# A change to a kernel

A Trainium2 kernel in raw Bass. Each change is traced through the code before it is run; then its result is given, and at the end why.

## The inputs

From the reference program:

~~~python
D_MODEL = 1024
BATCH = 1
SEQ = 256
DEPTH = 1
N_HEADS = 16
HEAD_DIM = 64
ATTN_WIDTH = N_HEADS * HEAD_DIM
KV_LATENT = 128
IDX_HEADS = 8
IDX_DIM = 64
TOPK_MAX = 256
Q_BLOCK = 128
RNN_WIDTH = 1024
RNN_BLOCKS = 16
RNN_BLOCK_DIM = RNN_WIDTH // RNN_BLOCKS
CONV_WIDTH = 4
LRU_C = 8.0
NORM_EPS = 1e-6
SPLITS = (ATTN_WIDTH, KV_LATENT, IDX_HEADS * IDX_DIM, IDX_DIM, IDX_HEADS, ATTN_WIDTH, RNN_WIDTH, RNN_WIDTH, 2 * D_MODEL)
IN_WIDTH = sum(SPLITS)
ROPE_THETA = 500000.0
MLA_HEADS = 8
MLA_NOPE = 64
MLA_ROPE = 32
MLA_V = 64
KV_LORA = 4 * MLA_V
Q_LORA = 3 * KV_LORA
ATTN_Q_BLOCK = 128
MOBA_HEADS = 8
MOBA_HD = 64
MOBA_ROT = MOBA_HD // 4
MOBA_BLOCK = 256
MOBA_TOPK = 3
MOBA_Q_CHUNK = 32
N_GROUPS = 4
EXPERTS_PER_GROUP = 8
N_EXPERTS = N_GROUPS * EXPERTS_PER_GROUP
EXPERT_TOPK = 2
EXPERT_FF = 256
EXPERT_BLOCK = 256
IN_WIDTH_2 = sum(IN_SPLITS)
_drawn_inputs = setup_inputs
def setup_inputs(seed=0):
    out = dict(first_inputs(seed))
    for name, value in second_inputs(seed + 1).items():
        if name != "x":
            out[name + "_2"] = value
    return out
def setup_inputs(seed=0):
    import zlib
    import numpy as np
    out = dict(_drawn_inputs(seed))
    spreads = {}
    factors = {'b_merge': 8.0,
     'kv_norm_gain': 8.0,
     'idx_ln_bias': 3.736,
     'conv_b': 2.815,
     'b_rg_a': 30.679,
     'b_rg_x': 8.0,
     'attn_norm_2': 7.525,
     'q_norm_2': 8.0,
     'kv_norm_2': 6.637,
     'b_router_group_2': 64.0,
     'final_norm_2': 21.599,
     'ffn_norm_2': 8.0,
     'b_router_expert_2': 21.76}
    for name, (base, spread) in spreads.items():
        noise = np.random.default_rng([zlib.crc32(name.encode()), seed]).standard_normal(out[name].shape)
        drawn = base * np.exp(spread * noise) if base else spread * noise
        out[name] = jnp.asarray(drawn.astype(out[name].dtype))
    for name, factor in factors.items():
        out[name] = (out[name] * factor).astype(out[name].dtype)
    return out
~~~

## The kernel

This version passes the check below. Parts that the changes do not touch are left out, as marked.

~~~python
import numpy as np
import concourse.bass as bass
from concourse import mybir
from contextlib import ExitStack
F32 = mybir.dt.float32
F32R = mybir.dt.float32r
I32 = mybir.dt.int32
U32 = mybir.dt.uint32
ACT = mybir.ActivationFunctionType
ALU = mybir.AluOpType
AX = mybir.AxisListType
P = 128
T = 256
NT = T // P
D = 1024
DC = D // P
EPS = 1e-6
BIG = 1e30
TAKEN = -3e38
H1, HD1, LAT = 16, 64, 128
IDXH, IDXD = 8, 64
# ... lines 22 to 24 left out
H2, HD2 = 8, 64
ROPE, MROT = 32, 16
QL, KL = 768, 256
QC, KC = QL // P, KL // P
MLA_SCALE = float((HD2 + ROPE) ** -0.5)
MOBA_SCALE = float(HD2 ** -0.5)
# ... lines 31 to 38 left out
CAUSAL = P + T
UNIT = 1024
RING = 6
DRING = 4
HI_UNITS = 2 * (RING - DRING)
PLAN = [
    ("ckv_kidx", [2], "dve"), ("qidx", [2, 4], "dve"), ("xrnn", [2, 4, 6, 8], "act"),
    ("q", [2, 4, 6, 8], "act"), ("gattn", [2, 4, 6, 8], "dve"), ("grnn", [2, 4, 6, 8], "dve"),
# ... lines 47 to 54 stand in the diff
_u = 0
for _name, _ends, _eng in PLAN:
    FILL0[_name], UNIT0[_name] = len(UNITS_AT), _u
    for _e in _ends:
        UNITS_AT.append(_u + _e)
# ... lines 60 to 65 left out
NORMS = [(8, D), (1, LAT), (1, 1), (8, D), (8, D), (6, QL), (2, KL), (8, D)]
N_X, N_CKV, N_KIDX, N_FIN1, N_ATT2, N_CQ, N_CKV2, N_FFN = range(8)
SQ0 = [sum((c + 1) // 2 for c, _ in NORMS[:k]) for k in range(9)]
NM0 = [sum(c for c, _ in NORMS[:k]) for k in range(9)]
# ... lines 70 to 86 left out
def build(nc, x_t, vecs, consts, w_widx, w_rg, w_uk, w_uv, w_kr, w_router, w_dense, w_expert, final_row, out):
    ctx = ExitStack()
    with ctx:
        def sb(name, shape, dt=F32):
            return ctx.enter_context(nc.sbuf_tensor(name, shape, dt))
        def sem(name):
            return ctx.enter_context(nc.semaphore(name))
# ... lines 94 to 100 left out
        hT = sb2("hT", [P, DC, T])
        scr = sb2("scr", [P, DC, T])
        widx_w = sb2("widx_w", [P, DC, IDXH])
        widx_hi = sb2("widx_hi", [P, DC, IDXH])
        wkr = sb2("wkr", [P, DC, 2 * ROPE])
# ... lines 106 to 108 left out
        xT = sb("xT", [P, DC, T])
        wrt = sb("wrt", [P, DC, NG + NE])
        wu = sb("wu", [P, 2 * UNIT])
        root = sb("root", [P, T])
        rinv = sb("rinv", [P, T])
        halfb = sb("halfb", [P, 32])
        both_gains = sb("both_gains", [P, 8])
        sp = sb("sp", [P, 10, 8])
# ... lines 117 to 119 left out
        small = sb2("small", [P, 5 * 1024])
        def at(region, off, *dims):
            n = 1
            for d in dims:
                n *= d
            v = region[:, off:off + n]
            if len(dims) == 2:
                v = v.rearrange("p (a b) -> p a b", a=dims[0])
            if len(dims) == 3:
                v = v.rearrange("p (a b c) -> p a b c", a=dims[0], b=dims[1])
            return v
        K = 1024
        wuk = at(wu, 0, H1 // 2, 2 * HD1)
        wuv = at(wu, K, H1, HD1)
        S = at(attn, 0, 2, CAUSAL)
# ... lines 135 to 146 left out
        u_hi, o_hi, m_hi = la, ra, ib
# ... lines 148 to 154 left out
        widx = at(small, 2 * K + 256, 2, IDXH)
# ... lines 156 to 161 left out
        cqT = at(big, 0, QC, T)
        ckT = at(big, 6 * 256, KC, T)
        qb = at(big, 2 * K, 4, T)
        kb = at(big, 3 * K, 4, T)
        vb = at(big, 4 * K, 2, 512)
        qh = at(big, 5 * K, H2, T)
        kh = at(big, 7 * K, H2, T)
        vh = at(big, 9 * K, 2, 512)
        tg2 = at(big, 10 * K, 16, T)
        oA = at(big, 14 * K, 4, T)
        oB = at(big, 15 * K, 4, T)
        cq_hi = at(big, 10 * K, QC, T)
        ck_hi = at(big, 11 * K + 512, KC, T)
        wkr_hi = at(big, 12 * K, DC, 2 * ROPE)
# ... lines 176 to 181 stand in the diff
        htok = at(big, 8 * K, NT, D)
        sw = at(big, 16 * K, 2, NT, P)
        actT = at(small, 0, 2, 2, 2 * WIN)
        swT = at(small, 256, 2, T)
        xe = at(small, 2 * K, 2, DC, P)
        y_out = at(small, 2 * K, NT, D)
        rlogT = at(small, 4 * K, T)
        ye = at(small, 4 * K, 2, 512)
        sel = at(cst, CST["sin_mla"] + T, 2, NT, P)
        last_gain = at(cst, CST["dist"], D)
        wide_ring = [wu[:], attn[:, 0:2 * UNIT], big[:, 4 * K:6 * K], big[:, 6 * K:8 * K],
# ... lines 193 to 195 left out
                     hT.rearrange("p c t -> p (c t)"), xT.rearrange("p c t -> p (c t)")]
        NSLOT = len(wide_ring)
        rt = at(small, K, 1024)
        def V(name, i=0, n=1):
            return vec[:, VEC[name] + i:VEC[name] + i + n]
        def C(name, n, i=0):
            return cst[:, CST[name] + i:CST[name] + i + n]
        ident, ones = C("ident", P), V("ones", 0, P)
        D0, D1, L0, L1, TB, QB, OB, UB = [ctx.enter_context(nc.psum_tensor(n, [P, 512], F32))
                                          for n in ("D0", "D1", "L0", "L1", "TB", "QB", "OB", "UB")]
        DB, LB = [D0, D1], [L0, L1]
        ACC = [[D0, D1], [TB, UB]]
# ... lines 208 to 214 stand in the diff
                                            "last_gain")}
        unit_done, panel_used = sem("unit_done"), sem("expert_panel_used")
        rel = {"act": sem("bank_released_by_act"), "dve": sem("bank_released_by_dve")}
        sq, ssq, rooted, rinvd, normed = [sem(n) for n in ("squared", "sumsq_ready", "rooted", "rinv_ready", "normed")]
        tanhd = sem("tanh_ready")
        vstep, astep = sem("vector_step"), sem("scalar_step")
        mean_ready, centered, kidx_ready, widx_mm, widx_ready = [sem(n) for n in (
            "mean_ready", "centered", "kidx_ready", "widx_matmul", "widx_ready")]
        idx_mm, idx_relu, idx_acc = sem("idx_scores"), sem("idx_relu"), sem("idx_accumulated")
        mask_ready = sem("mask_ready")
        padded, conv_done, gate_mm, gates, decay, sq_a, m_ready, rt_m, h_ready = [sem(n) for n in (
            "conv_padded", "conv_done", "rg_gates_matmul", "rg_gates_ready", "decay_ready", "decay_squared",
            "m_ready", "m_rooted", "gated_h_ready")]
        sp_step, sp_act, sp_ready = sem("softplus_step"), sem("softplus_act"), sem("softplus_ready")
        kk_mm, kk_ready = sem("keys_matmul"), sem("keys_ready")
        v1_mm, v1_ready = sem("values_matmul"), sem("values_ready")
        logits, biased, maxed, expd, probs = [sem(n) for n in ("logits", "biased", "maxed", "expd", "probs")]
        pt_mm, pt_ready, o_mm, o_ready = [sem(n) for n in ("probs_transposed", "pt_ready", "o_matmul", "o_ready")]
        mixed = sem("mixed_ready")
        kr_mm, kr_ready = sem("krope_matmul"), sem("krope_ready")
        swap_mm, rotated = sem("swap_matmul"), sem("moba_rotated")
        rlog_mm, rlog_kept, rlog, gate_neg, expg, topd, expt, onehot, cnt_mm, flagged = [
# ... lines 237 to 243 stand in the diff
            "slot_weights_t_ready")]
        gu_done, gate_t, silu_e, act_ready, at_mm, at_ready, y_mm, ye_ready, comb = [sem(n) for n in (
            "gate_up_done", "expert_gate_tanh", "expert_silu", "expert_act_ready", "act_transposed", "act_t_ready",
            "down_done", "down_kept", "experts_added")]
        x2_ready, x2_sq, x2_ms, x2_root, x2_inv, out_scaled = [sem(n) for n in (
            "layer_out_ready", "layer_out_squared", "layer_out_mean_square", "layer_out_root", "layer_out_inverse",
            "layer_out_scaled")]
        stored = sem("stored")
        def r32(ap):
            return bass.AP(rounded[ap.tensor.name], ap.offset, ap.ap)
# ... lines 254 to 257 left out
        def freed(eng, f):
            eng.wait_ge(rel[RELEASE[f]], RELEASED[f])
        def kept(eng, stage, i):
            freed(eng, FILL0[stage] + i)
        def filled(eng, stage, i):
            f = FILL0[stage] + i
            if eng is rounding["engine"]:
                rounding["advance"](UNITS_AT[f] + HI_UNITS)
            eng.wait_ge(unit_done, UNITS_AT[f])
            return DB[f % 2]
# ... lines 268 to 273 left out
        def x1_src(eng, stage):
            def src(c, w):
                kept(eng, stage, c // 2)
                return xT[:, c:c + w, :]
            return src
        block = ctx.enter_context(nc.Block())
        @block.sync
        def _(sp_):
            def panel(slot, src):
                return sp_.dma_start(ring[:, slot, :], src).then_inc(arrived[slot], 16)
# ... lines 284 to 288 left out
            sp_.dma_start(widx_w[:], w_widx.rearrange("p (c t) -> p c t", c=DC)).then_inc(s_in["widx"], 16)
# ... lines 290 to 295 left out
            sp_.dma_start(wkr[:], w_kr.rearrange("p (c t) -> p c t", c=DC)).then_inc(s_in["wkr"], 16)
            sp_.dma_start(wrt[:], w_router.rearrange("p (c t) -> p c t", c=DC)).then_inc(s_in["wrt"], 16)
            laps = DENSE_PANELS // DRING - 1
            with sp_.Fori(1, laps) as lap:
                for slot in range(DRING):
                    sp_.wait_ge(unit_done, lap * (2 * DRING) + (2 * slot + 2 - 2 * DRING))
# ... lines 302 to 305 left out
            def dense(p):
                sp_.wait_ge(unit_done, 2 * (p - DRING) + 2)
# ... lines 308 to 312 left out
            sp_.wait_ge(o_mm, H1 + 2 * H2)
# ... lines 314 to 321 left out
            sp_.wait_ge(unit_done, UNIT0["out2"])
# ... lines 323 to 344 left out
        def _(pe):
            mm = nc.tensor.matmul
            seen = [0]
            def unit(n):
                if n >= seen[0]:
                    pe.wait_ge(lo_ready, n + 1)
                    seen[0] = n + 1
                return hi_unit(n), dense_unit(n)
            def mm3(out_, w, x, ws, xs_, start, stop):
                for m, (i, j) in enumerate(((0, 0), (0, 1), (1, 0))):
                    last = mm(out_, r32(w[i][ws]), r32(x[j][xs_]), start=start and m == 0, stop=stop and m == 2)
                return last
            def open_bank(stage, i):
                f = FILL0[stage] + i
                if f >= 2:
                    freed(pe, f - 2)
                return DB[f % 2]
            def chunk(stage, c, src, kc=DC, split=None, per=2):
                bank = open_bank(stage, c // 2) if c % 2 == 0 else DB[(FILL0[stage] + c // 2) % 2]
                w = unit(UNIT0[stage] + c)
                dst = bank[:, (c % 2) * T:(c % 2 + 1) * T]
                if split is None:
                    for k in range(kc):
                        last = mm3(dst, w, src, np.s_[:, k * P:(k + 1) * P], np.s_[:, k, :], k == 0, k == kc - 1)
                else:
                    for k in range(kc):
                        if k % per == 0:
                            pe.wait_ge(hi_of[split], k // per + 1)
                        for i in range(2):
                            mm(dst, r32(w[i][:, k * P:(k + 1) * P]), r32(src[0][:, k, :]),
                               start=(k + i == 0), stop=False)
                    for k in range(kc):
                        if k % per == 0:
                            pe.wait_ge(lo_of[split], k // per + 1)
                        last = mm(dst, r32(w[0][:, k * P:(k + 1) * P]), r32(src[1][:, k, :]),
                                  start=False, stop=(k == kc - 1))
                last.then_inc(unit_done, 1)
            h2 = (scr, hT)
            def sumsq(n, lhs=None, src=scr):
                nch = NORMS[n][0]
                if n:
                    pe.wait_ge(rooted, n)
                for c in range(nch):
                    pe.wait_ge(sq, SQ0[n] + c // 2 + 1)
                    last = mm(UB[:, 0:T], ones if lhs is None else lhs, src[:, c, :],
                              start=(c == 0), stop=(c == nch - 1))
                last.then_inc(ssq, 1)
# ... lines 392 to 405 left out
            x0 = (x0_hi, x0_lo)
# ... lines 407 to 436 left out
            def rg_gates(c):
                pe.wait_ge(conv_done, c + 1)
                pe.wait_ge(idx_relu, IDXH)
                if c >= 2:
                    pe.wait_ge(gates, c - 1)
# ... lines 442 to 451 left out
            pe.wait_ge(normed, NM0[N_CKV] + 1)
# ... lines 453 to 459 left out
            def score_pair(a, q_of, k_of):
                pe.wait_ge(biased, a) if a else pe.wait_ge(gates, 8)
                for tt in range(NT):
                    c0, n = (0, P) if tt == 0 else (P, T)
                    for j in range(2):
                        last = mm(LB[j][:, c0:c0 + n], q_of(j, tt), k_of(j, n), start=True, stop=True)
                        if tt:
                            last.then_inc(logits, 1)
# ... lines 468 to 474 left out
            def pv_pair(a, v_of):
# ... lines 476 to 478 left out
                dst = [o_bank(a // 2)[HD1 * j:HD1 * (j + 1)] for j in range(2)]
# ... lines 480 to 495 left out
            def keys(m):
                if m:
                    pe.wait_ge(kk_ready, m)
                mm(QB[:, 0:T], wuk[:, m, :], cT, start=True, stop=True).then_inc(kk_mm, 1)
            keys(0)
            for m in range(H1 // 2 + 1):
                if m == H1 // 2:
                    pe.wait_ge(lo_of["u"], 4)
# ... lines 504 to 516 left out
                if m + 1 < H1 // 2:
                    keys(m + 1)
                fill()
            while rtodo:
                fill()
            for c in range(8):
# ... lines 523 to 549 stand in the diff
            for i in range(2):
                bank = open_bank("vb", i)
            vb_banks = [DB[(FILL0["vb"] + i) % 2] for i in range(2)]
            for k in range(DC):
                w = unit(UNIT0["vb"] + k // 2)
                for tt in range(NT):
                    last = mm3(vb_banks[tt][:, 0:512], h2, w, np.s_[:, k, tt * P:(tt + 1) * P],
# ... lines 557 to 571 stand in the diff
                for k in range(KC):
# ... lines 573 to 588 stand in the diff
                    for k in range(4):
                        last = mm3(bank[:, m * T:(m + 1) * T], w, src,
                                   np.s_[:, (m * 4 + k) * P:(m * 4 + k + 1) * P], np.s_[:, k, :], k == 0, k == 3)
                last.then_inc(unit_done, 1)
            moba_todo = list(range(4))
            def gate_fill():
                if todo:
                    chunk(*todo.pop(0), h2)
                else:
                    half_chunk("omoba", moba_todo.pop(0), (ob_hi, oB))
            for m in range(H2 + 1):
                a = H1 + 2 * m
# ... lines 601 to 616 stand in the diff
                    transposes(a - 2)
                gate_fill()
                if m:
                    transposes(a - 1)
                if m < H2:
                    gate_fill()
                if m:
                    h, v = (2 * m - 2) % H2, (vb if 2 * m - 2 < H2 else vh)
                    pe.wait_ge(rooted, N_CKV2 + 1)
                    pv_pair(a - 2, lambda j, s: v[:, s, (h + j) * HD2:(h + j + 1) * HD2])
            while moba_todo:
                gate_fill()
            pe.wait_ge(lo_of["oa"], 4)
# ... lines 630 to 635 left out
            for k in range(DC):
                pe.wait_ge(normed, NM0[N_FFN] + k + 1)
# ... lines 638 to 654 left out
            pe.wait_ge(pt_ready, H1 + 2 * H2)
            pe.wait_ge(rooted, N_FFN + 1)
# ... lines 657 to 665 left out
            mm(QB[:, 2 * NE:4 * NE], ones, A, start=True, stop=True).then_inc(cnt_mm, 1)
# ... lines 667 to 786 left out
        def _(act):
            A_ = nc.scalar.activation
            taken = [0]
            def advance(n):
                while taken[0] < min(n, DENSE_UNITS):
                    j = taken[0]
                    if j % 2 == 0:
                        act.wait_ge(arrived[(j // 2) % DRING], 16 * (j // 2 // DRING + 1))
                    if j >= HI_UNITS:
                        act.wait_ge(unit_done, j - HI_UNITS + 1)
                    A_(r32(hi_unit(j)), dense_unit(j), ACT.Copy).then_inc(hi_ready, 1)
                    taken[0] += 1
            rounding["engine"], rounding["advance"] = act, advance
            def round_pieces(name, full, hi, wait, pieces=4, per=2):
                for i in range(pieces):
                    wait(i)
                    A_(r32(hi[:, per * i:per * i + per, :]), full[:, per * i:per * i + per, :],
                       ACT.Copy).then_inc(hi_of[name], 1)
            def squares(n, src, dst=scr):
                nch = NORMS[n][0]
                if n and dst is scr:
                    act.wait_ge(ssq, n)
                for c in range(0, nch, 2):
                    w = min(2, nch - c)
                    A_(dst[:, c:c + w, :], src(c, w), ACT.Square).then_inc(sq, 1)
            def rootmean(n):
                act.wait_ge(ssq, n + 1)
                if n:
                    act.wait_ge(rinvd, n)
                act.wait_ge(vstep, 1)
                A_(root[:], UB[:, 0:T], ACT.Sqrt, bias=sp[:, 9, 0:1], scale=1.0 / NORMS[n][1]).then_inc(rooted, 1)
# ... lines 818 to 845 left out
            A_(widx, QB[:, 0:2 * IDXH].rearrange("p (a b) -> p a b", a=2), ACT.Copy,
               scale=float(IDXH ** -0.5)).then_inc(widx_ready, 1)
            def conv_in(i):
                bank = filled(act, "xrnn", i)
# ... lines 850 to 859 left out
            def q_in(i):
                bank = filled(act, "q", i)
                A_(qT[:, 2 * i:2 * i + 2, :], bank[:, :].rearrange("p (a b) -> p a b", a=2), ACT.Copy,
                   scale=float(HD1 ** -0.5)).then_inc(rel["act"], 1)
            def rg_tanh(c):
                act.wait_ge(gate_mm, c + 1)
                A_(ra[:, c, :], LB[c % 2][:, 0:T], ACT.Tanh, bias=halfb[:, 16 + c:17 + c], scale=0.5)
                A_(ib[:, c, :], LB[c % 2][:, T:2 * T], ACT.Tanh, bias=halfb[:, 24 + c:25 + c],
                   scale=0.5).then_inc(gates, 1)
# ... lines 869 to 883 left out
            act.wait_ge(gates, 8)
            act.wait_ge(sp_ready, 1)
            act.wait_ge(conv_done, 8)
            def decays(c0, c1):
                for c in range(c0, c1):
                    A_(la[:, c, :], ra[:, c, :], ACT.Exp, bias=sp[:, 8, c:c + 1], scale=sp[:, 8, c:c + 1]).then_inc(decay, 1)
                    act.wait_ge(decay, 2 * c + 1)
                    A_(ra[:, c, :], ra[:, c, :], ACT.Tanh, bias=sp[:, 7, c:c + 1], scale=sp[:, 7, c:c + 1]).then_inc(decay, 1)
                if c1 == 8:
                    for i in range(4):
                        A_(lru_m[:, 2 * i:2 * i + 2, :], la[:, 2 * i:2 * i + 2, :], ACT.Square).then_inc(sq_a, 1)
            def exps(a):
# ... lines 896 to 898 left out
                for tt in range(NT):
                    c0, n = (0, P) if tt == 0 else (P, T)
                    last = A_(E[:, a % 2, c0:c0 + n], S[:, a % 2, c0:c0 + n], ACT.Exp,
                              bias=stat[:, a % 2, 0, tt:tt + 1], accum_out=stat[:, a % 2, 1, tt:tt + 1])
                last.then_inc(expd, 1)
            def ptcopy(a):
# ... lines 905 to 907 left out
                A_(PT[:, a % 2, :], TB[:, 0:CAUSAL], ACT.Copy).then_inc(pt_ready, 1)
            def half_tanh(f, stage, i):
                bank = filled(act, stage, i)
                if f >= 2:
                    act.wait_ge(rel["dve"], f - 1)
                A_(th[:, f % 2, :], bank[:, :], ACT.Tanh, scale=0.5).then_inc(tanhd, 1)
            def merge_gate(i):
                bank = filled(act, "merge", i)
# ... lines 916 to 920 left out
                last.then_inc(rel["act"], 1)
            def keys_in(m):
# ... lines 923 to 925 left out
                A_(kk[:, m % 2, :], QB[:, 0:T], ACT.Copy).then_inc(kk_ready, 1)
# ... lines 927 to 932 left out
            for m in range(H1 // 2 + 1):
# ... lines 934 to 941 left out
                if m < H1 // 2:
                    exps(2 * m + 1)
                    side_gate(2 * m)
                if m + 1 < H1 // 2:
                    keys_in(m + 1)
                if m < H1 // 2:
                    side_gate(2 * m + 1)
                if m < 2:
                    decays(4 * m, 4 * m + 4)
                if m == 2:
                    act.wait_ge(m_ready, 1)
# ... lines 953 to 1000 stand in the diff
                        ptcopy(H1 + 2 * m - 2 + j)
                    if m < H2:
                        exps(H1 + 2 * m + j)
                if m < H2:
                    bank = filled(act, "gates", m)
                    A_(tg2[:, 2 * m:2 * m + 2, :], bank[:, :].rearrange("p (a b) -> p a b", a=2), ACT.Tanh,
                       scale=0.5).then_inc(rel["act"], 1)
            advance(UNITS_AT[FILL0["omla"] + 3] + HI_UNITS)
            round_pieces("m2", tg2, m2_hi, lambda i: act.wait_ge(mixed, 4 + i + 1))
            advance(DENSE_UNITS)
            squares(N_FFN, x1_src(act, "out2"))
            rootmean(N_FFN)
            for n in range(4):
                act.wait_ge(htok_mm, n + 1)
                A_(htok[:, n // 2, (n % 2) * 512:(n % 2 + 1) * 512], LB[n % 2][:, :], ACT.Copy).then_inc(htok_ready, 1)
            for tt in range(NT):
                act.wait_ge(gate_neg, 1)
                A_(rt[:, 392 + 4 * tt:396 + 4 * tt], OB[:, tt * P:tt * P + NG], ACT.Exp,
                   bias=rt[:, 384 + tt:385 + tt], accum_out=rt[:, 386 + tt:387 + tt]).then_inc(expg, 1)
# ... lines 1020 to 1022 left out
            def stage(g, half):
# ... lines 1024 to 1026 left out
                A_(xe[:, g % 2, 4 * half:4 * half + 4, :], X[:, :].rearrange("p (a b) -> p a b", a=4),
                   ACT.Copy).then_inc(xe_ready, 1)
            def sw_in(p):
# ... lines 1030 to 1032 left out
                A_(swT[:, p % 2, :], M[:, 0:T], ACT.Copy).then_inc(swt_ready, 1)
# ... lines 1034 to 1039 left out
            def layer_out():
                act.wait_ge(x2_ready, 1)
                for tt in range(NT):
# ... lines 1043 to 1047 left out
                    A_(stat[:, tt, 2, 0:1], stat[:, tt, 1, 0:1], ACT.Sqrt, bias=sp[:, 9, 0:1],
                       scale=1.0 / D).then_inc(x2_root, 1)
# ... lines 1050 to 1073 left out
            with act.Else():
                for p in range(PAIRS):
                    with act.Fori(0, WINDOWS) as j:
                        w = j + (p * WINDOWS + 1)
                        act.wait_ge(gathered, w + 2)
                        A_(xe[:, 0, :, 0:2 * WIN], X[:, :].rearrange("p (a b) -> p a b", a=DC), ACT.Copy).then_inc(xe_ready, 1)
                        act.wait_ge(swt_mm, w + 1)
                        A_(swT[:, 0, :], M[:, 0:T], ACT.Copy).then_inc(swt_ready, 1)
# ... lines 1082 to 1099 left out
        def _(dve):
            v = nc.vector
            count = [0]
            def step(ins):
                count[0] += 1
                ins.then_inc(vstep, 1)
                dve.wait_ge(vstep, count[0])
            def stt(out_, in0, scalar, in1, op0=ALU.mult, op1=ALU.mult):
                return v.scalar_tensor_tensor(out=out_, in0=in0, scalar=scalar, in1=in1, op0=op0, op1=op1)
# ... lines 1109 to 1125 left out
            def split(name, full, hi, i, per=1):
# ... lines 1127 to 1135 left out
            def scaled(stage, i, dst, scale):
                bank = filled(dve, stage, i)
# ... lines 1138 to 1147 left out
            step(v.tensor_tensor(both_gains[:], V("final_norm_gain", 0, 8), V("attn_norm_2", 0, 8), ALU.mult))
# ... lines 1149 to 1193 left out
            for c in range(8):
# ... lines 1195 to 1197 left out
                for t in (2, 1, 0):
                    ins = stt(u[:, c, :], xr[:, c, 1 + t:1 + t + T], V("conv_w", t * 8 + c), u[:, c, :],
# ... lines 1200 to 1202 left out
                ins.then_inc(conv_done, 1)
            def bias_max(a):
# ... lines 1205 to 1209 left out
                if kind == 0:
                    ins = stt(sa, Dm, float(2.0 ** (-8.0 * (a + 1) / H1)), LB[a % 2][:, 0:CAUSAL], ALU.mult, ALU.add)
                else:
                    ins = stt(sa, LB[a % 2][:, 0:CAUSAL], MOBA_SCALE if a < H1 + H2 else MLA_SCALE,
                              C("causal", CAUSAL), ALU.mult, ALU.add)
                ins.then_inc(biased, 1)
# ... lines 1216 to 1226 left out
            def silu2(f, stage, i, dst):
                bank = DB[(FILL0[stage] + i) % 2]
                dve.wait_ge(tanhd, f + 1)
                stt(dst[:, 2 * i:2 * i + 2, :], th[:, f % 2, :].rearrange("p (a b) -> p a b", a=2), 1.0,
                    bank[:, :].rearrange("p (a b) -> p a b", a=2), ALU.add, ALU.mult).then_inc(rel["dve"], 1)
            dve.wait_ge(mask_ready, 1)
            def lru(i):
                if i == 0:
                    dve.wait_ge(sq_a, 4)
                    stt(lru_m, lru_m, 1.0, ra, ALU.add, ALU.mult).then_inc(m_ready, 1)
# ... lines 1237 to 1245 left out
                elif i < 11:
                    c = 2 * (i - 7)
                    kept(dve, "grnn", i - 7)
                    stt(u[:, c:c + 2, :], u[:, c:c + 2, :], 0.5, sr[:, c:c + 2, :]).then_inc(h_ready, 1)
                    dve.wait_ge(h_ready, i - 6)
                    split("u", u, u_hi, i - 7, 2)
            def gated_out(n):
                dve.wait_ge(o_mm, 2 * n + 2)
                kept(dve, "gattn", n // 2)
                stt(oT[:, n, :], o_bank(n)[:, 0:T], 0.5, sg[:, n, :]).then_inc(o_ready, 1)
# ... lines 1256 to 1276 left out
            def proj_end(stage, i, gate, other=None):
                bank = filled(dve, stage, i)
                g = gate[:, 2 * i:2 * i + 2, :]
                stt(g, g, 1.0, bank[:, :].rearrange("p (a b) -> p a b", a=2), ALU.add,
                    ALU.mult).then_inc(rel["dve"], 1)
# ... lines 1282 to 1293 stand in the diff
            gated_out(7)
            split_out(7)
            for i in range(1, 4):
                proj_end("rproj", i, tm_r)
# ... lines 1298 to 1305 stand in the diff
            dve.wait_ge(rinvd, N_FIN1 + 1)
            dve.wait_ge(ssq, N_ATT2 + 1)
# ... lines 1308 to 1313 stand in the diff
            step(v.tensor_tensor(ss2, ss2, rinv[:], ALU.mult))
# ... lines 1315 to 1326 stand in the diff
            cosb = C("cos_moba", T).unsqueeze(1).to_broadcast([P, 2, T])
            sinb = C("sin_moba", T).unsqueeze(1).to_broadcast([P, 2, T])
            def rotate(i):
                x2 = (qb if i < 2 else kb)[:, (i % 2) * 2:(i % 2) * 2 + 2, :]
                r = rot[:, 0, :].rearrange("p (a b) -> p a b", a=2)
                dve.wait_ge(swap_mm, i + 1)
                step(v.tensor_tensor(r, LB[i % 2][:, :].rearrange("p (a b) -> p a b", a=2), sinb, ALU.mult))
                step(v.tensor_tensor(x2, x2, cosb, ALU.mult))
                v.tensor_tensor(x2, x2, r, ALU.add).then_inc(rotated, 1)
# ... lines 1336 to 1350 stand in the diff
                    kept(dve, "uq", i - 1)
                b3 = bank[:, :].rearrange("p (a b) -> p a b", a=2)
                h2 = slice(2 * i, 2 * i + 2)
                cosq = cst[64:96, CST["cos_mla"]:CST["cos_mla"] + T].unsqueeze(1).to_broadcast([32, 2, T])
                sinq = cst[96:128, CST["sin_mla"]:CST["sin_mla"] + T].unsqueeze(1).to_broadcast([32, 2, T])
                r = rot[64:96, :, :].rearrange("p r (a b) -> p r a b", a=2)
                v.tensor_copy(qh[0:64, h2, :], b3[0:64])
                step(v.tensor_tensor(r[:, 0], b3[64:96], cosq, ALU.mult))
                step(v.tensor_tensor(r[:, 1], b3[96:128], sinq, ALU.mult))
                v.tensor_tensor(qh[64:96, h2, :], r[:, 0], r[:, 1], ALU.add).then_inc(rel["dve"], 1)
            def head_out(n):
                dve.wait_ge(o_mm, H1 + 2 * n + 2)
                dst = oB if n < 4 else oA
                v.tensor_copy(dst[:, n % 4, :], o_bank(n)[:, 0:T]).then_inc(o_ready, 1)
# ... lines 1365 to 1380 left out
            kept(dve, "gates", 7)
            proj_end("omoba", 0, tg_b)
            head_out(7)
            proj_end("omoba", 1, tg_b)
            head_split(7)
            for i in range(2, 4):
                proj_end("omoba", i, tg_b)
# ... lines 1388 to 1394 stand in the diff
            v.memset(rt[:, 0:16], TAKEN).then_inc(padz, 1)
            norm(N_FFN, lambda c: xT[:, c, :], lambda c: hT[:, c, :], "ffn_norm_2")
            def pair(a, n):
                return rt[:, a:a + 2 * n].rearrange("p (a b) -> p a b", a=2)
            iota = C("iota", SLOTS)
# ... lines 1400 to 1409 left out
            v.tensor_scalar(rlogT[0:NG + NE, :], QB[0:NG + NE, 0:T], V("b_router")[0:NG + NE], None,
                            ALU.add).then_inc(rlog_kept, 1)
# ... lines 1412 to 1436 left out
            v.tensor_tensor(pair(320, NE), OH[:, :, 0, :], OH[:, :, 1, :], ALU.add).then_inc(onehot, 1)
            v.tensor_scalar(negm, gtop[:, :, 0], -1.0, None, ALU.mult).then_inc(gate_neg, 1)
            v.tensor_tensor(diff, etop[:, :, 1], etop[:, :, 0], ALU.subtract).then_inc(topd, 1)
            dve.wait_ge(onehot, 1)
            v.tensor_scalar(rank, pair(320, NE), -1.0, BIG, ALU.add, ALU.mult).then_inc(vstep, 1)
# ... lines 1442 to 1531 left out
def chunks_of(w):
    k, m = w.shape
    return w.reshape(k // P, P, m // P, P).transpose(2, 1, 0, 3).reshape(m // P, P, k)
# ... lines 1535 to 1569 left out
    return np.ascontiguousarray(np.concatenate([c[n] for n in CST], 1).astype(f))
def pack(g):
# ... lines 1572 to 1575 left out
    cut = np.cumsum([0, QL, KL, ROPE, 512, 512, 512, D, D])
    cq, ck, kr, qb, kb, vb, gA, gB = [w2[:, a:b] for a, b in zip(cut[:-1], cut[1:])]
    half = ROPE // 2
    uq = g["w_uq_2"][0].reshape(QL, H2, HD2 + ROPE)
    uq = np.concatenate([uq, uq[:, :, HD2 + half:], uq[:, :, HD2:HD2 + half]], 2)
    uqu = np.pad(chunks_of(uq.reshape(QL, H2 * P)), ((0, 0), (0, 0), (0, UNIT - QL)))
    ukv = g["w_ukv_2"][0].reshape(KL, H2, 2 * HD2)
    uk = chunks_of(ukv[:, :, :HD2].reshape(KL, 512)).transpose(1, 0, 2).reshape(P, UNIT)
    uv = k_major(ukv[:, :, HD2:].reshape(KL, 512)).reshape(P, UNIT)
# ... lines 1585 to 1591 stand in the diff
    dense = np.concatenate(parts, 0)
    dense = dense.reshape(-1, 2, P, UNIT).transpose(0, 2, 1, 3).reshape(-1, P, 2 * UNIT)
    gate, up, down = (g[n][0] for n in ("w_exp_gate_2", "w_exp_up_2", "w_exp_down_2"))
    gu = np.stack([gate, up], 1).reshape(NE, 2, 2, 4, P, FF).transpose(0, 2, 4, 1, 3, 5).reshape(NE, 2, P, 2 * UNIT)
    dn = down.reshape(NE, 2, P, D).transpose(0, 2, 1, 3).reshape(NE, P, 2 * UNIT)
# ... lines 1597 to 1600 left out
    idx2 = lambda a: np.concatenate([a, a])
    cols = {"conv_w": g["conv_w"][0].reshape(CONV * 8, P).T, "idx_ln_gain": idx2(g["idx_ln_gain"][0])[:, None],
            "idx_ln_bias": idx2(g["idx_ln_bias"][0])[:, None], "final_norm_gain": by_chunk(g["final_norm_gain"]),
# ... lines 1604 to 1614 left out
    wkr = k_major(np.concatenate([kr, kr[:, half:], kr[:, :half]], 1)).reshape(P, -1)
# ... lines 1616 to 1635 left out
~~~

## The check

Each version is built for the chip and then run in the instruction-level simulator with its race detector on. The run must end, and the outputs must be finite and agree with the reference within bounds. A version can fail by a data race, a semaphore race, a deadlock, NaN or inf, wrong values, a read of memory that it has not written, or a refusal by the build. The simulator fills memory that was never written with NaN and refuses most reads of bytes that still belong to an earlier tile.

## Change 1, to the kernel above

~~~diff
--- before.py
+++ after.py
@@ -47,8 +47,8 @@
     ("merge", [2, 4, 6, 8, 10, 12, 14, 16], "act"), ("rproj", [2, 4, 6, 8], "dve"),
     ("aproj", [2, 4, 6, 8], "dve"), ("out1", [2, 4, 6, 8], "dve"),
     ("cq", [2, 4, 6], "act"), ("ckv2", [2], "act"), ("qb", [2, 4], "act"), ("kb", [2, 4], "act"),
-    ("vb", [4, 4], "act"), ("uq", [2, 4, 6, 8], "dve"), ("ukvk", [1, 1], "act"),
-    ("ukvv", [1, 1], "act"), ("gates", [2, 4, 6, 8, 10, 12, 14, 16], "act"),
+    ("vb", [4, 4], "act"), ("uq", [2, 4, 6, 8], "dve"), ("ukvv", [1, 1], "act"),
+    ("ukvk", [1, 1], "act"), ("gates", [2, 4, 6, 8, 10, 12, 14, 16], "act"),
     ("omoba", [1, 2, 3, 4], "dve"), ("omla", [1, 2, 3, 4], "dve"), ("out2", [2, 4, 6, 8], "dve"),
 ]
 FILL0, UNIT0, UNITS_AT, RELEASE = {}, {}, [], []
@@ -176,6 +176,8 @@
         ob_hi, oa_hi = at(big, 0, 4, T), at(big, K, 4, T)
         m2_hi = at(big, 2 * K, 8, T)
         ss2 = at(small, 4 * K + 256, T)
+        eps_s2, raw_ms = at(small, 4 * K + 512, T), at(small, 4 * K + 768, T)
+        x1_hi, x1_lo = at(small, 0, 8, T), at(small, 2 * K, 8, T)
         cq_sq = at(big, 14 * K, QC, T)
         ck_sq = at(big, 15 * K + 512, KC, T)
         rot = at(big, 16 * K + 256, 2, 512)
@@ -208,7 +210,7 @@
         arrived = [sem(f"panel_arrived_{i}") for i in range(DRING)]
         earrived = [sem(f"expert_panel_arrived_{i}") for i in range(NSLOT)]
         hi_ready, lo_ready = sem("unit_rounded"), sem("unit_rest_ready")
-        SPLITS = ("x0", "x", "widx", "u", "o", "m1", "att2", "wkr", "cq", "ck", "ob", "oa", "m2")
+        SPLITS = ("x0", "x", "widx", "u", "o", "m1", "x1", "att2", "wkr", "cq", "ck", "ob", "oa", "m2")
         hi_of = {n: sem(f"{n}_rounded") for n in SPLITS}
         lo_of = {n: sem(f"{n}_rest_ready") for n in SPLITS}
         s_in = {n: sem(f"in_{n}") for n in ("x0", "x1", "vec", "cst", "widx", "wrg", "wuk", "wuv", "wkr", "wrt",
@@ -237,7 +239,7 @@
             sem(n) for n in ("router_matmul", "router_logits_kept", "router_logits", "group_max", "group_exp", "top2",
                              "top2_exp", "onehot_ready", "rank_matmul", "crowded_flag_ready")]
         htok_mm, htok_ready, x2_in = sem("htok_transposed"), sem("htok_ready"), sem("residual_in_psum")
-        ms2_ready = sem("second_mean_square_ready")
+        ms2_ready, folded = sem("mean_square_ready"), sem("squares_folded")
         padz = sem("pads_zero")
         picked, gathered, xe_ready, weighted, swt_mm, swt_ready = [sem(n) for n in (
             "slots_picked", "tokens_gathered", "tokens_staged", "slot_weights_ready", "slot_weights_transposed",
@@ -523,27 +525,35 @@
                 chunk("aproj", c, (o_hi, oT), split="o" if c == 0 else None, per=1)
             for c in range(8):
                 chunk("out1", c, (m_hi, tm), split="m1" if c == 0 else None)
-            sumsq(N_FIN1)
+            x1 = (x1_hi, x1_lo)
+            def sum_folded(n, dst, src):
+                pe.wait_ge(folded, n - N_FIN1 + 1)
+                for c in range(2):
+                    last = mm(dst[:, 0:T], ones, src[:, c, :], start=(c == 0), stop=(c == 1))
+                last.then_inc(ssq, 1)
+            chunk("cq", 0, x1, split="x1")
+            chunk("cq", 1, x1)
             pe.wait_ge(o_ready, 8)
-            for c in range(DC):
-                pe.wait_ge(sq, SQ0[N_ATT2] + c // 2 + 1)
-                last = mm(QB[:, 0:T], ones, m_hi[:, c, :], start=(c == 0), stop=(c == DC - 1))
-            last.then_inc(ssq, 1)
-            for c in range(6):
-                chunk("cq", c, h2, split="att2" if c == 0 else None)
+            pe.wait_ge(rooted, N_FIN1)
+            sum_folded(N_FIN1, UB, scr)
+            chunk("cq", 2, x1)
+            sum_folded(N_ATT2, QB, hT)
+            for c in range(3, 6):
+                chunk("cq", c, x1)
             for c in range(2):
-                chunk("ckv2", c, h2)
+                chunk("ckv2", c, x1)
             for c in range(4):
-                chunk("qb", c, h2)
+                chunk("qb", c, h2, split="att2" if c == 0 else None)
+            sumsq(N_CQ, src=cq_sq)
             for c in range(4):
                 chunk("kb", c, h2)
+                if c == 0:
+                    sumsq(N_CKV2, src=ck_sq)
             def swap(i):
                 if i >= 2:
                     pe.wait_ge(rotated, i - 1)
                 src = (qb if i < 2 else kb)[:, (i % 2) * 2:(i % 2) * 2 + 2, :]
                 mm(LB[i % 2][:, :], C("swap", P), src, start=True, stop=True).then_inc(swap_mm, 1)
-            sumsq(N_CQ, src=cq_sq)
-            sumsq(N_CKV2, src=ck_sq)
             kept(pe, "qb", 1)
             swap(0)
             swap(1)
@@ -557,15 +567,28 @@
                                np.s_[:, (k % 2) * 512:(k % 2 + 1) * 512], k == 0, k == DC - 1)
                 if k % 2:
                     last.then_inc(unit_done, 1)
+                if k >= 5 and k % 2:
+                    swap(k // 2)
             pe.wait_ge(lo_of["wkr"], 1)
             for k in range(DC):
                 last = mm3(QB[0:2 * ROPE, 0:T], (wkr_hi, wkr), h2, np.s_[:, k, :], np.s_[:, k, :], k == 0, k == DC - 1)
             last.then_inc(kr_mm, 1)
-            swap(2)
-            swap(3)
             for h in range(H2):
                 chunk("uq", h, (cq_hi, cqT), kc=QC, split="cq" if h == 0 else None)
             pe.wait_ge(lo_of["ck"], 1)
+            w = unit(UNIT0["ukvv"])
+            for tt in range(NT):
+                bank = open_bank("ukvv", tt)
+                for k in range(KC):
+                    last = mm3(bank[:, 0:512], (ck_hi, ckT), w, np.s_[:, k, tt * P:(tt + 1) * P],
+                               np.s_[:, k * 512:(k + 1) * 512], k == 0, k == KC - 1)
+            last.then_inc(unit_done, 1)
+            def moba_scores(m):
+                score_pair(H1 + 2 * m, lambda j, tt: qb[HD2 * j:HD2 * (j + 1), m, tt * P:(tt + 1) * P],
+                           lambda j, n: kb[HD2 * j:HD2 * (j + 1), m, 0:n])
+            pe.wait_ge(rotated, 4)
+            kept(pe, "vb", 1)
+            moba_scores(0)
             w = unit(UNIT0["ukvk"])
             for m in range(4):
                 bank = open_bank("ukvk", m // 2) if m % 2 == 0 else DB[(FILL0["ukvk"] + m // 2) % 2]
@@ -573,16 +596,7 @@
                     last = mm3(bank[:, (m % 2) * T:(m % 2 + 1) * T], w, (ck_hi, ckT),
                                np.s_[:, (m * KC + k) * P:(m * KC + k + 1) * P], np.s_[:, k, :], k == 0, k == KC - 1)
             last.then_inc(unit_done, 1)
-            w = unit(UNIT0["ukvv"])
-            for tt in range(NT):
-                bank = open_bank("ukvv", tt)
-                for k in range(KC):
-                    last = mm3(bank[:, 0:512], (ck_hi, ckT), w, np.s_[:, k, tt * P:(tt + 1) * P],
-                               np.s_[:, k * 512:(k + 1) * 512], k == 0, k == KC - 1)
-            last.then_inc(unit_done, 1)
             todo = [("gates", c) for c in range(16)]
-            pe.wait_ge(rotated, 4)
-            kept(pe, "vb", 1)
             def half_chunk(stage, i, src):
                 bank, w = open_bank(stage, i), unit(UNIT0[stage] + i)
                 for m in range(2):
@@ -601,16 +615,15 @@
                 if m == H2:
                     pe.wait_ge(lo_of["ob"], 4)
                     gate_fill()
-                if m < H2 // 2:
-                    score_pair(a, lambda j, tt: qb[HD2 * j:HD2 * (j + 1), m, tt * P:(tt + 1) * P],
-                               lambda j, n: kb[HD2 * j:HD2 * (j + 1), m, 0:n])
-                elif m < H2:
+                if 0 < m < H2 // 2:
+                    moba_scores(m)
+                elif H2 // 2 <= m < H2:
                     h = 2 * m - H2
                     if h == 0:
                         kept(pe, "uq", 3)
                         kept(pe, "ukvk", 1)
                         kept(pe, "ukvv", 1)
-                        pe.wait_ge(kr_ready, 1)
+                        pe.wait_ge(kr_ready, 2)
                     score_pair(a, lambda j, tt: qh[0:HD2 + ROPE, h + j, tt * P:(tt + 1) * P],
                                lambda j, n: kh[0:HD2 + ROPE, h + j, 0:n])
                 if m:
@@ -953,48 +966,60 @@
                     A_(lru_m, lru_m, ACT.Sqrt).then_inc(rt_m, 1)
             advance(UNITS_AT[FILL0["aproj"] + 3] + HI_UNITS)
             round_pieces("m1", tm, m_hi, lambda i: act.wait_ge(mixed, i + 1))
+            for i in range(4):
+                advance(UNITS_AT[FILL0["out1"] + i] + HI_UNITS - (i == 3))
+                kept(act, "out1", i)
+                for c in (2 * i, 2 * i + 1):
+                    last = A_(r32(x1_hi[:, c, :]), xT[:, c, :], ACT.Copy, scale=both_gains[:, c:c + 1])
+                last.then_inc(hi_of["x1"], 1)
+                A_(scr[:, 2 * i:2 * i + 2, :], xT[:, 2 * i:2 * i + 2, :], ACT.Square).then_inc(sq, 1)
+                for c in (2 * i, 2 * i + 1):
+                    last = A_(hT[:, c, :], xT[:, c, :], ACT.Square, scale=V("final_norm_gain", c))
+                last.then_inc(sq, 1)
             advance(UNITS_AT[FILL0["out1"] + 3] + HI_UNITS)
-            squares(N_FIN1, x1_src(act, "out1"))
-            act.wait_ge(unit_done, UNITS_AT[FILL0["out1"] + 3])
-            for c in range(DC):
-                last = A_(m_hi[:, c, :], xT[:, c, :], ACT.Square, scale=V("final_norm_gain", c))
-                if c % 2:
-                    last.then_inc(sq, 1)
-            rootmean(N_FIN1)
-            act.wait_ge(ms2_ready, 1)
-            act.wait_ge(rinvd, N_ATT2)
-            A_(root[:], ss2, ACT.Sqrt, bias=sp[:, 9, 0:1], scale=1.0 / D).then_inc(rooted, 1)
-            round_pieces("att2", hT, scr, lambda i: act.wait_ge(normed, NM0[N_FIN1] + 2 * i + 2))
             def keep(stage, i, dst, n=2):
                 bank = filled(act, stage, i)
                 A_(dst, bank[:, :].rearrange("p (a b) -> p a b", a=n), ACT.Copy).then_inc(rel["act"], 1)
             act.wait_ge(unit_done, UNITS_AT[FILL0["aproj"] + 3])
-            for i in range(3):
-                keep("cq", i, cqT[:, 2 * i:2 * i + 2, :])
+            keep("cq", 0, cqT[:, 0:2, :])
+            rootmean(N_FIN1)
+            advance(UNIT0["cq"] + 3 + HI_UNITS)
+            act.wait_ge(ms2_ready, 1)
+            act.wait_ge(rinvd, N_ATT2)
+            A_(root[:], ss2, ACT.Sqrt, bias=sp[:, 9, 0:1], scale=1.0 / D).then_inc(rooted, 1)
+            keep("cq", 1, cqT[:, 2:4, :])
+            round_pieces("att2", hT, scr, lambda i: act.wait_ge(normed, NM0[N_FIN1] + 2 * i + 2))
+            keep("cq", 2, cqT[:, 4:6, :])
             keep("ckv2", 0, ckT)
-            for i in range(2):
-                keep("qb", i, qb[:, 2 * i:2 * i + 2, :])
             act.wait_ge(rel["act"], RELEASED[FILL0["ckv2"]])
             squares(N_CQ, lambda c, w: cqT[:, c:c + w, :], cq_sq)
             squares(N_CKV2, lambda c, w: ckT, ck_sq)
             for i in range(2):
-                keep("kb", i, kb[:, 2 * i:2 * i + 2, :])
-            rootmean(N_CQ)
-            rootmean(N_CKV2)
+                keep("qb", i, qb[:, 2 * i:2 * i + 2, :])
+            def root_raw(n):
+                act.wait_ge(ms2_ready, n - N_CQ + 2)
+                act.wait_ge(rinvd, n)
+                A_(root[:], raw_ms, ACT.Sqrt).then_inc(rooted, 1)
+            root_raw(N_CQ)
+            keep("kb", 0, kb[:, 0:2, :])
             round_pieces("cq", cqT, cq_hi, lambda i: act.wait_ge(normed, NM0[N_CQ] + 2 * i + 2), 3)
+            root_raw(N_CKV2)
             round_pieces("ck", ckT, ck_hi, lambda i: act.wait_ge(normed, NM0[N_CKV2] + 2), 1)
+            keep("kb", 1, kb[:, 2:4, :])
             for i in range(2):
                 bank = filled(act, "vb", i)
                 A_(vb[:, i, :], bank[:, :], ACT.Copy).then_inc(rel["act"], 1)
+            act.wait_ge(kr_ready, 1)
+            A_(kh[64:96, :, :], rinv[64:96, :].unsqueeze(1).to_broadcast([32, H2, T]), ACT.Copy).then_inc(kr_ready, 1)
             advance(UNITS_AT[FILL0["uq"] + 3] + HI_UNITS)
+            for i in range(2):
+                bank = filled(act, "ukvv", i)
+                A_(vh[:, i, :], bank[:, :], ACT.Copy).then_inc(rel["act"], 1)
             for i in range(2):
                 bank = filled(act, "ukvk", i)
                 v = bank[:, :].rearrange("p (a b) -> p a b", a=2)
                 A_(kh[0:64, 4 * i:4 * i + 4:2, :], v[0:64], ACT.Copy)
                 A_(kh[0:64, 4 * i + 1:4 * i + 4:2, :], v[64:128], ACT.Copy).then_inc(rel["act"], 1)
-            for i in range(2):
-                bank = filled(act, "ukvv", i)
-                A_(vh[:, i, :], bank[:, :], ACT.Copy).then_inc(rel["act"], 1)
             for m in range(H2 + 1):
                 for j in range(2):
                     if m:
@@ -1282,12 +1307,11 @@
                 if other is not None:
                     kept(dve, stage, i)
                     v.tensor_tensor(g, g, other[:, 2 * i:2 * i + 2, :], ALU.add).then_inc(mixed, 1)
-            def out_end(stage):
-                for i in range(4):
-                    bank = filled(dve, stage, i)
-                    r = xT[:, 2 * i:2 * i + 2, :]
-                    stt(r, bank[:, :].rearrange("p (a b) -> p a b", a=2), 0.5, r, ALU.mult,
-                        ALU.add).then_inc(rel["dve"], 1)
+            def out_end(stage, i):
+                bank = filled(dve, stage, i)
+                r = xT[:, 2 * i:2 * i + 2, :]
+                stt(r, bank[:, :].rearrange("p (a b) -> p a b", a=2), 0.5, r, ALU.mult,
+                    ALU.add).then_inc(rel["dve"], 1)
             tm_a, tm_r = tm[:, 0:8, :], tm[:, 8:16, :]
             kept(dve, "merge", 7)
             proj_end("rproj", 0, tm_r)
@@ -1298,8 +1322,23 @@
             for i in range(4):
                 proj_end("aproj", i, tm_a, tm_r)
             rest_of("m1", tm_a, m_hi)
-            out_end("out1")
-            kept(dve, "out1", 3)
+            def fold(src, i, ready):
+                dve.wait_ge(sq, ready)
+                ins = v.tensor_tensor(src[:, 0:2, :], src[:, 0:2, :], src[:, 2 * i:2 * i + 2, :], ALU.add)
+                ins.then_inc(folded, 1) if i == 3 else step(ins)
+            for i in range(4):
+                out_end("out1", i)
+                kept(dve, "out1", i)
+                dve.wait_ge(hi_of["x1"], i + 1)
+                for c in (2 * i, 2 * i + 1):
+                    last = stt(r32(x1_lo[:, c, :]), xT[:, c, :], both_gains[:, c:c + 1],
+                               r32(x1_hi[:, c, :]).bitcast(F32), ALU.mult, ALU.subtract)
+                last.then_inc(lo_of["x1"], 1)
+                if i:
+                    fold(scr, i, SQ0[N_FIN1] + 2 * i + 1)
+                    fold(hT, i, SQ0[N_FIN1] + 2 * i + 2)
+            dve.wait_ge(ssq, N_FIN1 + 1)
+            v.tensor_scalar(eps_s2, UB[:, 0:T], 1.0 / D, EPS, ALU.mult, ALU.add)
             dve.wait_ge(rooted, N_FIN1 + 1)
             dve.wait_ge(normed, NM0[N_FIN1])
             v.reciprocal(rinv[:], root[:]).then_inc(rinvd, 1)
@@ -1308,6 +1347,7 @@
             step(v.tensor_tensor(ss2, QB[:, 0:T], rinv[:], ALU.mult))
             v.tensor_tensor(ss2, ss2, rinv[:], ALU.mult).then_inc(ms2_ready, 1)
             dve.wait_ge(ms2_ready, 1)
+            step(v.tensor_scalar(raw_ms, ss2, 1.0 / D, EPS, ALU.mult, ALU.add))
             dve.wait_ge(rooted, N_ATT2 + 1)
             v.reciprocal(ss2, root[:]).then_inc(rinvd, 1)
             dve.wait_ge(rinvd, N_ATT2 + 1)
@@ -1315,12 +1355,18 @@
             for c in range(DC):
                 stt(hT[:, c, :], xT[:, c, :], both_gains[:, c:c + 1], ss2).then_inc(normed, 1)
             rest_of("att2", hT, scr)
+            step(stt(eps_s2, raw_ms, EPS, eps_s2))
             for c in range(DC):
                 stt(xT[:, c, :], xT[:, c, :], V("final_norm_gain", c), rinv[:]).then_inc(normed, 1)
             dve.wait_ge(s_in["wkr"], 16)
             split("wkr", wkr, wkr_hi, 0, DC)
+            def raw_mean(n):
+                dve.wait_ge(ssq, n + 1)
+                stt(raw_ms, UB[:, 0:T], 1.0 / NORMS[n][1], eps_s2, ALU.mult, ALU.add).then_inc(ms2_ready, 1)
             kept(dve, "ckv2", 0)
+            raw_mean(N_CQ)
             norm(N_CQ, lambda c: cqT[:, c, :], lambda c: cqT[:, c, :], "q_norm_2")
+            raw_mean(N_CKV2)
             norm(N_CKV2, lambda c: ckT[:, c, :], lambda c: ckT[:, c, :], "kv_norm_2")
             rest_of("cq", cqT, cq_hi, 3)
             rest_of("ck", ckT, ck_hi, 1)
@@ -1336,15 +1382,14 @@
                 dve.wait_ge(rotated, i + 1)
             rotate(0)
             rotate(1)
+            kept(dve, "kb", 1)
+            rotate(2)
+            rotate(3)
             dve.wait_ge(kr_mm, 1)
             step(v.tensor_tensor(rot[64:96, 0, 0:T], QB[0:32, 0:T], cst[0:32, CST["cos_mla"]:CST["cos_mla"] + T], ALU.mult))
             step(v.tensor_tensor(rot[64:96, 1, 0:T], QB[32:64, 0:T], cst[32:64, CST["sin_mla"]:CST["sin_mla"] + T], ALU.mult))
-            v.tensor_tensor(kh[64:96, :, :], rot[64:96, 0:1, 0:T].to_broadcast([32, H2, T]),
-                            rot[64:96, 1:2, 0:T].to_broadcast([32, H2, T]), ALU.add).then_inc(kr_ready, 1)
+            v.tensor_tensor(rinv[64:96, :], rot[64:96, 0, 0:T], rot[64:96, 1, 0:T], ALU.add).then_inc(kr_ready, 1)
             dve.wait_ge(kr_ready, 1)
-            kept(dve, "kb", 1)
-            rotate(2)
-            rotate(3)
             for i in range(4):
                 bank = filled(dve, "uq", i)
                 if i:
@@ -1388,7 +1433,8 @@
             for i in range(4):
                 proj_end("omla", i, tg_a, tg_b)
             rest_of("m2", tg_a, m2_hi)
-            out_end("out2")
+            for i in range(4):
+                out_end("out2", i)
             kept(dve, "out2", 3)
             v.memset(rlogT, 0.0).then_inc(padz, 1)
             gpad = rt[:, 0:16].rearrange("p (a b) -> p a b", a=2)
@@ -1585,7 +1631,7 @@
     parts = [chunks_of(a) for a in (np.concatenate([ckv, ki, ki], 1), qi, xr, q, ga, gr, mg,
                                     g["w_rnn_proj"][0], g["w_attn_proj"][0], g["w_out"][0], cq, ck, qb, kb)]
     parts.append(units_of(k_major(vb).reshape(P, 4 * UNIT)))
-    parts += [uqu, uk[None], uv[None], chunks_of(np.concatenate([gA, gB], 1))]
+    parts += [uqu, uv[None], uk[None], chunks_of(np.concatenate([gA, gB], 1))]
     for name in ("w_o_moba_2", "w_o_mla_2"):
         parts.append(units_of(chunks_of(g[name][0]).transpose(1, 0, 2).reshape(P, 4 * UNIT)))
     parts.append(chunks_of(g["w_out_2"][0]))
~~~

### Trace

1. Hunks in order.
   - PLAN: `ukvv` and `ukvk` change places.
   - Buffers: `eps_s2`, `raw_ms` and `x1_hi/x1_lo` are added in `small`.
   - Semaphores: an `x1` split pair and `folded` are added.
   - PE: cq and ckv2 now read `x1`. Square sums use folded chunks (UB for FIN1, QB for ATT2). Swaps 2 and 3 move into the vb loop. ukvv goes before ukvk, and the first MoBA scores go before ukvk. `kr_ready` is awaited at 2.
   - ACT: a per-piece loop writes `x1_hi`, `scr` and `hT`. `root_raw` is new, the `kh` rope copy moves to ACT, and the keeps are reordered.
   - DVE: `out_end` is split per piece, and `fold`, `eps_s2`, `raw_mean` and the rotations are new or moved. The kr sum goes to `rinv[64:96]`.
   - pack: `uv` goes before `uk`.

2. Is the PLAN swap consistent? `parts += [uqu, uv[None], uk[None], ...]` follows PLAN. PE issues ukvv then ukvk, and ACT releases `vh` twice then `kh` twice. Each stage has ends `[1, 1]` and one `unit_done` increment, as before. Bank opening: ukvv 0 and 1 wait for uq 2 and 3; ukvk 0 and 1 wait for ukvv 0 and 1, which ACT releases without needing ukvk. Consistent.

3. Bounds: `x1_hi` covers 0..2047 of `small`, `x1_lo` 2048..4095, `ss2` 4352..4607, `eps_s2` 4608..4863 and `raw_ms` 4864..5119. The tensor has 5120 columns, so the last one ends exactly at the edge. The other layer-1 occupants of `small` are mostly in omitted lines; on what is printed, none is live here.

4. x1 production. For piece i, DVE `out_end` releases the fill and ACT passes `kept(act, "out1", i)`. It writes two chunks of `x1_hi` and raises `hi_of["x1"]` to i+1. DVE waits for that, writes `x1_lo` and raises `lo_of["x1"]`. `chunk("cq", 0, x1, split="x1")` waits for hi 1..4 and lo 1..4 at k = 0, 2, 4, 6. Every byte is written before it is read, through the rounded view.

5. Squares: SQ0[N_FIN1] = 6. ACT raises `sq` twice per piece, scr at 6+2i+1 and hT at 6+2i+2. For i=1, `fold` waits for 9 and 10; for i=3, for 13 and 14. SQ0[N_CQ] = 14 agrees. Folds 1 and 2 use `step`, and the last ones raise `folded` to 1 (scr) and 2 (hT). `sum_folded` waits for 1 and 2 and adds chunks 0 and 1, which hold all eight. `ssq` becomes 4, then 5.

6. Do the new `scr` and `hT` squares overwrite PE operands? Layer-1 readers were issued before out1, and ACT has seen an out1 fill released after its `unit_done`. TensorE matmuls complete in program order, so those reads are over. Later `hT` is rewritten by DVE after `ssq` 5, and `scr` by ACT after `normed`, which follows it. Closed.

7. Can ACT, PE and DVE block each other? In piece 3 ACT rounds up to out1's end + 4 - 1, so cq units 0, 1 and 2 exist when x1 completes. `keep("cq", 0)` advances through cq+5, needing `unit_done` of cq 1 only. PE then does the FIN1 sum, cq 2, the ATT2 sum and cq 3. `advance(UNIT0["cq"] + 3 + HI_UNITS)` asks for cq 0..2 done, and cq 2 does not depend on that root. `ms2_ready` 1 needs `ssq` 5, which comes after cq 2. cq 4 needs cq 0 released, already done. qb 0 needs cq 2 kept, which follows the att2 rounding, and that needs only DVE. No cycle.

8. CQ and CKV2 roots: `sumsq(N_CQ)` waits for `rooted` 5. DVE `raw_mean` gives `ms2_ready` 2 and `root_raw` waits for 2 and `rinvd` 5. After `rooted` 6, PE overwrites UB and `ssq` becomes 7; only then does DVE rewrite `raw_ms`. ACT's read of the old value is therefore finished. kb 0 comes before the CKV2 sum and needs qb 0 kept, which ACT does before `root_raw`. Closed.

9. Arithmetic: with s = rinv·rinv2, cq_raw/sqrt(mean + EPS/s²) equals the old normalised cq. `eps_s2` first holds ms1+EPS and `raw_ms` holds ms2+EPS; `stt(eps_s2, raw_ms, EPS, eps_s2)` multiplies both by EPS. That is EPS/s². The root then takes no bias, as needed. Correct.

10. Rotations: opening vb 0 and vb 1 waits for kb 0 and kb 1, so swap(2) at k=5 and swap(3) at k=7 read finished keys. They wait for `rotated` 1 and 2, so LB0 and LB1 are drained. `moba_scores(0)` waits for `rotated` 4, and the loop skips m=0, so no pair is issued twice.

11. kr: DVE writes `rinv[64:96]` after both norms and raises `kr_ready` to 1. ACT waits for 1, broadcasts into `kh[64:96]` and raises it to 2, for which PE waits. The second increment is ordered after the first. The next rewrite of `rinv` is N_FFN's, behind the MLA scores. ACT waiting here holds no unit PE needs: the vb fill already advanced four uq units. Closed.

12. UB at FIN1: ACT `rootmean(N_FIN1)` reads UB after `ssq` 4, and DVE `v.tensor_scalar(eps_s2, UB[:, 0:T], ...)` also reads it after `ssq` 4, before its own wait on `rooted`. Is this a conflict? Neither writes, so no value depends on order, and the next PE write waits for `rooted` 5, which follows both. The Trainium skill's PSUM page, however, says ScalarE and VectorE reading one bank × quadrant together collide on the chip. Whether the simulator's detector counts read against read is not settled by the code. This remains open as a possible B.

13. Operand rules: `raw_mean` has one PSUM input and one SBUF input, which VectorE allows. ACT's per-partition scale and broadcast input are ordinary operands.

14. Weighing: counts, units, banks and algebra all close. The riskiest access is the double read of UB in step 12. Later overwriting is closed by `sumsq`'s wait on `rooted`, but the two reads themselves are unordered. The forecast is a pass, with a bank conflict on UB as the main alternative.

Verdict before the run: it passes the check (chance of passing: 62 in 100).

### Result

The version failed with a data race.

~~~text
PsumBankConflict: PSUM bank conflict (core 0): Activation READ(UB) and the earlier DVE READ(UB) both use PSUM bank 7, partitions 0-31, and nothing orders them: the earlier instruction is DVE instruction #316 and engine Activation is only synchronized with DVE instructions through #314.
Prior Instruction I-9822 : DVE TensorScalarPtr wait:S[sumsq_ready]>=4 out=[dt.float32@small_set+4608:[[5120, 128], [1, 256]]] in=[dt.float32@UB_set:[[512, 128], [1, 256]], 0.0009765625, 0.000001] op0=AluOpType.mult reverse0=False op1=AluOpType.add reverse1=False apply_transpose=False is_tensor_scalar_addr=False is_scalar_tensor_tensor=False is_tensor_tensor_scan=False negate_second_output=False 
Current Instruction I-7780 : ACT Activation wait:S[vector_step]>=1 out=[dt.float32@root_set:[[256, 128], [1, 256]]] in=[dt.float32@UB_set:[[512, 128], [1, 256]], dt.float32@sp_set+72:[[80, 128], [1, 1]], 0.0009765625, 0] func=ActivationFunctionType.Sqrt  update:S[rooted]++1
~~~

## Trying a fix

Step 12 found it. DVE #316, the TensorScalarPtr that writes small+4608 (`eps_s2`), and the ACT Sqrt of `rootmean(N_FIN1)` both read UB, bank 7, after `sumsq_ready` 4. Activation knows DVE only through #314. The DVE read belongs behind its existing wait on `rooted` 4.

~~~diff
--- before.py
+++ after.py
@@ -1339,6 +1339,6 @@
                     fold(hT, i, SQ0[N_FIN1] + 2 * i + 2)
             dve.wait_ge(ssq, N_FIN1 + 1)
+            dve.wait_ge(rooted, N_FIN1 + 1)
             v.tensor_scalar(eps_s2, UB[:, 0:T], 1.0 / D, EPS, ALU.mult, ALU.add)
-            dve.wait_ge(rooted, N_FIN1 + 1)
             dve.wait_ge(normed, NM0[N_FIN1])
             v.reciprocal(rinv[:], root[:]).then_inc(rinvd, 1)
~~~

The ACT read raises `rooted` to 4 on completion, so the moved DVE read follows it. The next UB write waits for `rooted` 5, which follows `ms2_ready` 1, raised by DVE after the moved read. No wait or count is added, and the moved DVE read raises no semaphore, so no new deadlock arises. `raw_mean` reads UB alone, because `root_raw` reads `raw_ms`. The remaining risk is a second fault hidden in left-out buffer lines. Chance of passing: 82 in 100.

The patched version passed the check.

The run confirms that the patch clears the reported conflict; the patched version was not run on a chip. It cures the fault: the DVE read of UB now follows the completed ACT read. What it gives up is the overlap of those two reads. The remaining `dve.wait_ge(ssq, N_FIN1 + 1)` is redundant, since `rooted` 4 implies it. The read could also stand later on DVE, before `ms2_ready` 1 is raised.

## Why change 1 failed

The deciding rule is in the message and in the Trainium skill's PSUM page: two engines may not use one bank and quadrant at once, read against read included. Before the change DVE read `root` here, behind its wait on `rooted`, and ACT alone read UB.

A chip would be harmed whenever the reads overlap: that page measured an error status and mostly wrong data for ScalarE and VectorE reads. This kernel was not run on one.

The trace in hindsight. Step 12 found the exact pair and then failed to judge it. It wrote "Neither writes, so no value depends on order", which contradicts the skill page it cited in the next sentence: colliding reads return wrong data. It then left the matter "not settled by the code", assuming without ground that the check might overlook a read pair. The printed waits already left the pair unordered, and with the page's rule that was enough to forecast a failure.

Step 14 repeated the error by ranking an open bank conflict below a pass; its claim that the banks all close is false for UB. The recounts in steps 5, 7 and 8 hold, as does the algebra in step 9. Step 12's claim that the next PE write of UB follows both reads is also right, but it does not separate the reads from each other. The patched version passed with only that order supplied, so no second fault showed.

To carry over. When a change adds an access to a PSUM bank, check each access that another engine makes to the same bank and quadrant. One of the two must be ordered after the other's completion, directly or through a chain of waits, even where neither writes.
